# A change to a kernel

A Trainium2 kernel in Tile. Each change is traced through the code before it is run; then its result is given, and at the end why.

## The reference

~~~python
import math
import jax, jax.numpy as jnp
from jax import lax
import numpy as np
D_MODEL = 1024
BATCH = 1
SEQ = 512
DEPTH = 2
N_MIXERS = 2
N_RET = (DEPTH + 1) // 2
N_LRU = DEPTH // 2
RET_HEADS = D_MODEL // 256
RET_DK = 256
RET_DV = 2 * RET_DK
RET_QK_W = RET_HEADS * RET_DK
RET_V_W = RET_HEADS * RET_DV
RET_CHUNK = 128
ROPE_BASE = 10000.0
LRU_WIDTH = 1536
LRU_BLOCK = 256
LRU_BLOCKS = LRU_WIDTH // LRU_BLOCK
LRU_CONV = 4
LRU_C = 8.0
D_FF = ((8 * D_MODEL // 3 + 255) // 256) * 256
NORM_EPS = 1e-6
kernel_name = "hybrid_retention_rglru_sandwich"
def rms_norm(x, g):
    xf = x.astype(jnp.float32)
    y = xf * lax.rsqrt(jnp.mean(xf * xf, axis=-1, keepdims=True) + NORM_EPS)
    return (y * g.astype(jnp.float32)).astype(x.dtype)
def rope(x, pos):
    half = x.shape[-1] // 2
    inv = 1.0 / (ROPE_BASE ** (jnp.arange(half, dtype=jnp.float32) / half))
    ang = pos.astype(jnp.float32)[:, None] * inv[None, :]
    cos = jnp.cos(ang)[None, :, None, :]
    sin = jnp.sin(ang)[None, :, None, :]
    x1, x2 = x[..., :half], x[..., half:]
    return jnp.concatenate([x1 * cos - x2 * sin, x1 * sin + x2 * cos], axis=-1)
def retention_mixer(x, w_in, w_out):
    B, S, _ = x.shape
    H, DK, DV, C = RET_HEADS, RET_DK, RET_DV, RET_CHUNK
    N = S // C
    proj = x @ w_in
    q, k, v, g = jnp.split(proj, [RET_QK_W, 2 * RET_QK_W, 2 * RET_QK_W + RET_V_W], axis=-1)
    pos = jnp.arange(S)
    q = rope(q.reshape(B, S, H, DK).astype(jnp.float32), pos)
    k = rope(k.reshape(B, S, H, DK).astype(jnp.float32), pos) * (DK ** -0.5)
    v = v.reshape(B, S, H, DV).astype(jnp.float32)
    log_gamma = jnp.log1p(-jnp.exp2(-5.0 - jnp.arange(H, dtype=jnp.float32)))
    idx = jnp.arange(C, dtype=jnp.float32)
    rel = idx[:, None] - idx[None, :]
    causal = rel >= 0
    decay = jnp.where(causal[None],
                      jnp.exp(jnp.where(causal, rel, 0.0)[None] * log_gamma[:, None, None]),
                      0.0)
    q_decay = jnp.exp((idx[:, None] + 1.0) * log_gamma[None, :])
    k_decay = jnp.exp((C - 1.0 - idx[:, None]) * log_gamma[None, :])
    chunk_decay = jnp.exp(C * log_gamma)
    qc = q.reshape(B, N, C, H, DK)
    kc = k.reshape(B, N, C, H, DK)
    vc = v.reshape(B, N, C, H, DV)
    scores = jnp.einsum('bnqhd,bnkhd->bnhqk', qc, kc) * decay[None, None]
    intra = jnp.einsum('bnhqk,bnkhe->bnqhe', scores, vc)
    def step(state, inp):
        qi, ki, vi = inp
        out = jnp.einsum('bchd,bhde->bche', qi, state) * q_decay[None, :, :, None]
        state = state * chunk_decay[None, :, None, None] + jnp.einsum(
            'bchd,bche->bhde', ki * k_decay[None, :, :, None], vi)
        return state, out
    state0 = jnp.zeros((B, H, DK, DV), jnp.float32)
    _, inter = lax.scan(step, state0, (qc.transpose(1, 0, 2, 3, 4),
                                       kc.transpose(1, 0, 2, 3, 4),
                                       vc.transpose(1, 0, 2, 3, 4)))
    o = (intra + inter.transpose(1, 0, 2, 3, 4)).reshape(B, S, H, DV)
    mu = jnp.mean(o, axis=-1, keepdims=True)
    oc = o - mu
    o = oc * lax.rsqrt(jnp.mean(oc * oc, axis=-1, keepdims=True) + NORM_EPS)
    o = o.reshape(B, S, RET_V_W).astype(x.dtype) * jax.nn.silu(g)
    return o @ w_out
def rglru_mixer(x, w_in, conv_w, conv_b, gate_w, gate_b, a_param, w_out):
    B, S, _ = x.shape
    proj = x @ w_in
    y_branch, u = jnp.split(proj, 2, axis=-1)
    y_branch = jax.nn.gelu(y_branch, approximate=True)
    u = lax.conv_general_dilated(
        u, conv_w[:, None, :], window_strides=(1,), padding=[(LRU_CONV - 1, 0)],
        dimension_numbers=('NWC', 'WIO', 'NWC'), feature_group_count=LRU_WIDTH) + conv_b
    ub = u.reshape(B, S, LRU_BLOCKS, LRU_BLOCK)
    gates = jnp.einsum('bsnk,gnkj->gbsnj', ub, gate_w) + gate_b[:, None, None]
    gates = jax.nn.sigmoid(gates.astype(jnp.float32)).reshape(2, B, S, LRU_WIDTH)
    r, i = gates[0], gates[1]
    log_a = -LRU_C * r * jax.nn.softplus(-a_param.astype(jnp.float32))
    a = jnp.exp(log_a)
    mult = jnp.sqrt(-jnp.expm1(2.0 * log_a))
    b = mult * (i * u.astype(jnp.float32))
    def combine(lhs, rhs):
        a1, b1 = lhs
        a2, b2 = rhs
        return a1 * a2, a2 * b1 + b2
    _, h = lax.associative_scan(combine, (a, b), axis=1)
    return (h.astype(x.dtype) * y_branch) @ w_out
def swiglu_ffn(x, w_in, w_out):
    gate, up = jnp.split(x @ w_in, 2, axis=-1)
    return (jax.nn.silu(gate) * up) @ w_out
def setup_inputs(seed: int = 0) -> dict:
    key = jax.random.key(seed)
    ks = jax.random.split(key, 16)
    f32 = jnp.float32
    def normal(k, shape, fan_in):
        return jax.random.normal(k, shape, f32) * (fan_in ** -0.5)
    x = jax.random.normal(ks[0], (BATCH, SEQ, D_MODEL), f32)
    ret_w_in = normal(ks[1], (N_RET, D_MODEL, 2 * RET_QK_W + 2 * RET_V_W), D_MODEL)
    ret_w_out = normal(ks[2], (N_RET, RET_V_W, D_MODEL), RET_V_W)
    lru_w_in = normal(ks[3], (N_LRU, D_MODEL, 2 * LRU_WIDTH), D_MODEL)
    lru_conv_w = normal(ks[4], (N_LRU, LRU_CONV, LRU_WIDTH), LRU_CONV)
    lru_conv_b = 0.01 * jax.random.normal(ks[5], (N_LRU, LRU_WIDTH), f32)
    lru_gate_w = normal(ks[6], (N_LRU, 2, LRU_BLOCKS, LRU_BLOCK, LRU_BLOCK), LRU_BLOCK)
    lru_gate_b = 0.01 * jax.random.normal(ks[7], (N_LRU, 2, LRU_BLOCKS, LRU_BLOCK), f32)
    a0 = jax.random.uniform(ks[8], (N_LRU, LRU_WIDTH), f32, minval=0.9, maxval=0.999)
    lru_a_param = jnp.log(a0) - jnp.log1p(-a0)
    lru_w_out = normal(ks[9], (N_LRU, LRU_WIDTH, D_MODEL), LRU_WIDTH)
    norm_g = 1.0 + 0.02 * jax.random.normal(ks[10], (DEPTH, 4, D_MODEL), f32)
    ffn_w_in = normal(ks[11], (DEPTH, D_MODEL, 2 * D_FF), D_MODEL)
    ffn_w_out = normal(ks[12], (DEPTH, D_FF, D_MODEL), D_FF)
    return {"x": x, "ret_w_in": ret_w_in, "ret_w_out": ret_w_out,
            "lru_w_in": lru_w_in, "lru_conv_w": lru_conv_w, "lru_conv_b": lru_conv_b,
            "lru_gate_w": lru_gate_w, "lru_gate_b": lru_gate_b, "lru_a_param": lru_a_param,
            "lru_w_out": lru_w_out, "norm_g": norm_g,
            "ffn_w_in": ffn_w_in, "ffn_w_out": ffn_w_out}
def reference(x, ret_w_in, ret_w_out, lru_w_in, lru_conv_w, lru_conv_b, lru_gate_w,
              lru_gate_b, lru_a_param, lru_w_out, norm_g, ffn_w_in, ffn_w_out):
    for layer in range(DEPTH):
        j = layer // N_MIXERS
        h = rms_norm(x, norm_g[layer, 0])
        if layer % N_MIXERS == 0:
            m = retention_mixer(h, ret_w_in[j], ret_w_out[j])
        else:
            m = rglru_mixer(h, lru_w_in[j], lru_conv_w[j], lru_conv_b[j], lru_gate_w[j],
                            lru_gate_b[j], lru_a_param[j], lru_w_out[j])
        x = x + rms_norm(m, norm_g[layer, 1])
        f = swiglu_ffn(rms_norm(x, norm_g[layer, 2]), ffn_w_in[layer], ffn_w_out[layer])
        x = x + rms_norm(f, norm_g[layer, 3])
    return x
_drawn_inputs = setup_inputs
def setup_inputs(seed=0):
    import zlib
    import numpy as np
    out = dict(_drawn_inputs(seed))
    spreads = {}
    factors = {'lru_gate_b': 22.854}
    for name, (base, spread) in spreads.items():
        noise = np.random.default_rng([zlib.crc32(name.encode()), seed]).standard_normal(out[name].shape)
        drawn = base * np.exp(spread * noise) if base else spread * noise
        out[name] = __import__('jax').numpy.asarray(drawn.astype(out[name].dtype))
    for name, factor in factors.items():
        out[name] = (out[name] * factor).astype(out[name].dtype)
    return out
~~~

## The kernel

This version passes the check below.

~~~python
from contextlib import ExitStack
import numpy as np
import concourse.bass as bass
import concourse.tile as tile
from concourse import mybir
from concourse._compat import with_exitstack
F32 = mybir.dt.float32
F32R = mybir.dt.float32r
I32 = mybir.dt.int32
AF = mybir.ActivationFunctionType
ALU = mybir.AluOpType
P = 128
S = 512
D = 1024
KD = D // P
HEADS = 4
RW = 1536
NB = 6
DFF = 2816
KF = DFF // P
EPS = 1e-6
GAMMA_L0 = -5.0
BIG = 66
WRAW = 3
WBUF = 6
FIRST = 3
FULL = ((0, S),)
HALVES = ((0, S // 2), (S // 2, S))
@with_exitstack
def trunk(ctx: ExitStack, tc: tile.TileContext, t: dict):
    nc = tc.nc
    act, dve, pool, pe = nc.scalar, nc.vector, nc.gpsimd, nc.tensor
    cp = ctx.enter_context(tc.tile_pool(name="cp", bufs=1))
    bp = ctx.enter_context(tc.tile_pool(name="bp", bufs=BIG))
    wp = ctx.enter_context(tc.tile_pool(name="wp", bufs=WBUF))
    sp = ctx.enter_context(tc.tile_pool(name="sp", bufs=2))
    pp = ctx.enter_context(tc.tile_pool(name="pp", bufs=6, space=bass.MemoryType.PSUM))
    def big(name, dt=F32):
        return bp.tile([P, S], dt, tag="big", name=name)
    def acc(name):
        return pp.tile([P, S], F32, tag="acc", name=name)
    def aux(name):
        return pp.tile([P, S], F32, tag="aux", name=name, bufs=2)
    def chunk(src, cols, name):
        raw = wp.tile([P, 1024], F32, tag="raw", name=f"wr_{name}", bufs=WRAW)
        hi = wp.tile([P, 1024], F32R, tag="whi", name=f"wh_{name}")
        lo = wp.tile([P, 1024], F32R, tag="wlo", name=f"wl_{name}")
        nc.sync.dma_start(raw[:, :cols], src)
        act.copy(hi[:, :cols], raw[:, :cols])
        dve.tensor_tensor(lo[:, :cols], raw[:, :cols], hi[:, :cols].bitcast(F32), op=ALU.subtract)
        return hi, lo
    def mm3(out, l, r, first, last):
        (lh, ll), (rh, rl) = l, r
        pe.matmul(out, lhsT=lh, rhs=rh, start=first, stop=False)
        pe.matmul(out, lhsT=lh, rhs=rl, start=False, stop=False)
        pe.matmul(out, lhsT=ll, rhs=rh, start=False, stop=last)
    def weights(name, w, K):
        return [chunk(w[:, c:min(c + 4, K)].rearrange("p k m -> p (k m)"), 256 * (min(c + 4, K) - c), f"{name}_{c}")
                for c in range(0, K, 4)]
    def products(ps, cks, K, X, a, b):
        for c in range(0, K, 4):
            hi, lo = cks[c // 4]
            for m in range(2):
                for k in range(c, min(c + 4, K)):
                    o = (k - c) * 256 + m * P
                    mm3(ps[m][:, a:b], (hi[:, o:o + P], lo[:, o:o + P]),
                        (X[k][0][:, a:b], X[k][1][:, a:b]), k == 0, k == K - 1)
    def groups(names, ws, K, X, spans=FULL):
        cks = [weights(n, w, K) for n, w in zip(names, ws)]
        pss = [[acc(f"ps_{n}_{m}") for m in range(2)] for n in names]
        for a, b in spans:
            for ps, ck in zip(pss, cks):
                products(ps, ck, K, X, a, b)
        return pss
    ident = cp.tile([P, P], F32, name="ident")
    nc.sync.dma_start(ident, t["ident"])
    ones_sq = cp.tile([P, P], F32, name="ones_sq")
    pool.memset(ones_sq, 1.0)
    ng = cp.tile([P, 8, KD], F32, name="ng")
    nc.sync.dma_start(ng, t["norm_g"])
    def rchain(ssq, a, b, n, name, out):
        nt = (b - a) // P
        ps = aux(f"st_{name}_{a}")
        for i in range(nt):
            pe.matmul(ps[:, i:i + 1], lhsT=ssq[:, a + i * P:a + (i + 1) * P], rhs=ones_sq[:, 0:1], start=True, stop=True)
        m = sp.tile([P, 4], F32, tag="m", name=f"m_{name}_{a}")[:, :nt]
        y = sp.tile([P, 4], F32, tag="y", name=f"y_{name}_{a}", bufs=4)[:, :nt]
        ti = sp.tile([P, 4], I32, tag="ti", name=f"ti_{name}_{a}")[:, :nt]
        tm = sp.tile([P, 4], F32, tag="tm", name=f"tm_{name}_{a}")[:, :nt]
        dve.tensor_scalar(out=m, in0=ps[:, :nt], scalar1=1.0 / n, scalar2=EPS, op0=ALU.mult, op1=ALU.add)
        dve.tensor_scalar(out=ti, in0=m.bitcast(I32), scalar1=1, scalar2=None, op0=ALU.logical_shift_right)
        dve.tensor_scalar(out=y.bitcast(I32), in0=ti, scalar1=-1, scalar2=0x5F3759DF, op0=ALU.mult, op1=ALU.add)
        dve.tensor_scalar(out=m, in0=m, scalar1=-0.5, scalar2=None, op0=ALU.mult)
        for _ in range(3):
            dve.tensor_tensor(tm, y, y, op=ALU.mult)
            dve.tensor_tensor(tm, tm, m, op=ALU.mult)
            dve.scalar_tensor_tensor(out=y, in0=tm, scalar=1.5, in1=y, op0=ALU.add, op1=ALU.mult)
        pr = aux(f"rb_{name}_{a}")
        for i in range(nt):
            dg = sp.tile([P, P], F32, tag="dg", name=f"dg_{name}_{a}_{i}", bufs=4)
            dve.tensor_scalar(out=dg, in0=ident, scalar1=y[:, i:i + 1], scalar2=None, op0=ALU.mult)
            pe.matmul(pr[:, i * P:(i + 1) * P], lhsT=ones_sq, rhs=dg, start=True, stop=True)
        if out is not None:
            act.copy(out[:, a:b], pr[:, :b - a])
        return pr, y
    def split(src, name, a=0, b=S, into=None):
        hi, lo = into or (big(f"{name}_hi", F32R), big(f"{name}_lo", F32R))
        act.copy(hi[:, a:b], src[:, a:b])
        dve.tensor_tensor(lo[:, a:b], src[:, a:b], hi[:, a:b].bitcast(F32), op=ALU.subtract)
        return hi, lo
    class Pre:
        def __init__(self, gi, name):
            self.gi, self.name = gi, name
            self.X = [None] * KD
            self.ssq = None
            self.rb = big(f"rb_{name}")
            self.cols = {}
        def add(self, j, x, a, b):
            if self.X[j] is None:
                self.X[j] = (big(f"X{self.name}_{j}h", F32R), big(f"X{self.name}_{j}l", F32R))
            hi, lo = self.X[j]
            g = ng[:, self.gi, j:j + 1]
            act.activation(hi[:, a:b], x[:, a:b], AF.Copy, scale=g)
            dve.scalar_tensor_tensor(out=lo[:, a:b], in0=x[:, a:b], scalar=g, in1=hi[:, a:b].bitcast(F32), op0=ALU.mult, op1=ALU.subtract)
            if j == 0:
                if self.ssq is None:
                    self.ssq = big(f"pssq_{self.name}")
                act.square(self.ssq[:, a:b], x[:, a:b])
            else:
                sq = big(f"psq_{self.name}_{j}_{a}")
                act.square(sq[:, a:b], x[:, a:b])
                pool.tensor_tensor(self.ssq[:, a:b], self.ssq[:, a:b], sq[:, a:b], op=ALU.add)
            if j == KD - 1:
                _, y = rchain(self.ssq, a, b, D, f"pre{self.name}", self.rb)
                for i in range((b - a) // P):
                    self.cols[a // P + i] = y[:, i:i + 1]
    def out_proj(name, w, K, H, gi, x_src, pre, out=None):
        yg = [big(f"y{name}_{j}") for j in range(KD)]
        xs = [None] * KD
        for j in range(KD):
            xs[j] = x_src(j)
        st = big(f"ssq_{name}")
        def tile_done(j, ps, a, b):
            if j == 0:
                act.square(st[:, a:b], ps[:, a:b])
            else:
                sq = big(f"sq_{name}_{j}_{a}")
                act.square(sq[:, a:b], ps[:, a:b])
                dve.tensor_tensor(st[:, a:b], st[:, a:b], sq[:, a:b], op=ALU.add)
            act.activation(yg[j][:, a:b], ps[:, a:b], AF.Copy, scale=ng[:, gi, j:j + 1])
        for g in range(KD // 2):
            last = g == KD // 2 - 1
            cks = weights(f"{name}{g}", w[g], K)
            for a, b in HALVES if last else FULL:
                ps = [acc(f"ps_{name}{g}_{m}_{a}") for m in range(2)]
                products(ps, cks, K, H, a, b)
                for m in range(2):
                    tile_done(2 * g + m, ps[m], a, b)
                if not last:
                    continue
                pr, _ = rchain(st, a, b, D, f"post{name}", None)
                for j in range(KD):
                    dve.tensor_tensor(yg[j][:, a:b], yg[j][:, a:b], pr[:, :b - a], op=ALU.mult)
                    dve.tensor_tensor(yg[j][:, a:b], yg[j][:, a:b], xs[j][:, a:b], op=ALU.add)
                    if pre is not None:
                        pre.add(j, yg[j], a, b)
                    else:
                        nc.sync.dma_start(out[j * P:(j + 1) * P, a:b], yg[j][:, a:b])
        return yg
    pre0 = Pre(0, "r")
    def load_x(j):
        x = big(f"x_{j}")
        nc.sync.dma_start(x, t["x"][j * P:(j + 1) * P])
        return x
    for j in range(KD):
        pre0.add(j, load_x(j), 0, S)
    X = pre0.X
    rb = pre0.rb
    cosr, sinr = big("cosr"), big("sinr")
    for tb, src in ((cosr, "cos"), (sinr, "sin")):
        raw = big(f"{src}_raw")
        nc.sync.dma_start(raw, t[src])
        dve.tensor_tensor(tb, raw, rb, op=ALU.mult)
    def rope(ps, name):
        a, b, c = big(f"{name}_a"), big(f"{name}_b"), big(f"{name}_c")
        dve.tensor_tensor(a, ps[0], cosr, op=ALU.mult)
        dve.tensor_tensor(b, ps[1], sinr, op=ALU.mult)
        dve.tensor_tensor(a, a, b, op=ALU.subtract)
        dve.tensor_tensor(b, ps[0], sinr, op=ALU.mult)
        dve.tensor_tensor(c, ps[1], cosr, op=ALU.mult)
        dve.tensor_tensor(b, b, c, op=ALU.add)
        return split(a, f"{name}1"), split(b, f"{name}2")
    Hf = []
    for h in range(HEADS):
        dec = sp.tile([P, 640], F32, tag="dec", name=f"dec_{h}", bufs=1)
        nc.sync.dma_start(dec, t["decay"][h])
        for ps in groups([f"q{h}"], [t["w_q"][h]], KD, X):
            q = rope(ps, f"q{h}")
        for ps in groups([f"k{h}"], [t["w_k"][h]], KD, X):
            k = rope(ps, f"k{h}")
        pv = [acc(f"pv{h}_{i}") for i in range(4)]
        for c in range(4):
            hi, lo = chunk(t["w_v"][h][:, 2 * c:2 * c + 2].rearrange("p k m -> p (k m)"), 1024, f"v{h}_{c}")
            for i in range(4):
                for kk in range(2):
                    kt = 2 * c + kk
                    mm3(pv[i], (X[kt][0][:, i * P:(i + 1) * P], X[kt][1][:, i * P:(i + 1) * P]),
                        (hi[:, kk * 512:(kk + 1) * 512], lo[:, kk * 512:(kk + 1) * 512]), kt == 0, kt == KD - 1)
        V = []
        for i in range(4):
            vs = big(f"vs{h}_{i}")
            sm = sp.tile([P, 1], F32, tag="sm", name=f"sm{h}_{i}", bufs=4)
            act.activation(vs, pv[i], AF.Copy, scale=pre0.cols[i], accum_out=sm)
            nm = sp.tile([P, 1], F32, tag="nm", name=f"nm{h}_{i}", bufs=4)
            dve.tensor_scalar(out=nm, in0=sm, scalar1=-1.0 / 512, scalar2=None, op0=ALU.mult)
            vh, vl = big(f"v{h}_{i}h", F32R), big(f"v{h}_{i}l", F32R)
            act.activation(vh, vs, AF.Identity, bias=nm)
            dve.scalar_tensor_tensor(out=vl, in0=vs, scalar=nm, in1=vh.bitcast(F32), op0=ALU.add, op1=ALU.subtract)
            V.append((vh, vl))
        Sc = []
        sh = [big(f"s{h}_{i}h", F32R) for i in range(3)]
        sl = [big(f"s{h}_{i}l", F32R) for i in range(3)]
        for i in range(4):
            q0 = min(i * P, 256)
            n = S - q0
            ps = acc(f"psc{h}_{i}")
            for d in range(2):
                mm3(ps[:, :n], (k[d][0][:, i * P:(i + 1) * P], k[d][1][:, i * P:(i + 1) * P]),
                    (q[d][0][:, q0:], q[d][1][:, q0:]), d == 0, d == 1)
            sf = big(f"sf{h}_{i}")
            d0 = P + q0 - i * P
            dve.tensor_tensor(sf[:, :n], ps[:, :n], dec[:, d0:d0 + n], op=ALU.mult)
            o = 256 if i == 3 else 0
            hi, lo = sh[min(i, 2)][:, o:o + n], sl[min(i, 2)][:, o:o + n]
            act.copy(hi, sf[:, :n])
            dve.tensor_tensor(lo, sf[:, :n], hi.bitcast(F32), op=ALU.subtract)
            Sc.append((hi, lo, q0, n))
        sg = []
        for g in range(2):
            for ps in groups([f"g{h}_{g}"], [t["w_g"][2 * h + g]], KD, X):
                for m in range(2):
                    gr = big(f"sg{h}_{2 * g + m}")
                    dve.tensor_tensor(gr, ps[m], rb, op=ALU.mult)
                    act.activation(gr, gr, AF.Silu)
                    sg.append(gr)
        ssq = None
        for e in range(4):
            ps = acc(f"pav{h}_{e}")
            for i in range(4):
                hi, lo, q0, n = Sc[i]
                mm3(ps[:, q0:], (V[i][0][:, e * P:(e + 1) * P], V[i][1][:, e * P:(e + 1) * P]), (hi, lo), i == 0, i == 3)
            sq = big(f"osq{h}_{e}")
            act.square(sq, ps)
            if ssq is None:
                ssq = sq
            else:
                pool.tensor_tensor(ssq, ssq, sq, op=ALU.add)
            dve.tensor_tensor(sg[e], ps, sg[e], op=ALU.mult)
        pr, _ = rchain(ssq, 0, S, 512, f"gn{h}", None)
        for e in range(4):
            dve.tensor_tensor(sg[e], sg[e], pr, op=ALU.mult)
            Hf.append(sg[e])
    H = [split(x, f"Hr{i}") for i, x in enumerate(Hf)]
    pre = Pre(2, "f0")
    x1 = out_proj("ro", t["w_ro"], 16, H, 1, load_x, pre)
    def ffn(layer, pre, x, nxt, out=None):
        X, rb = pre.X, pre.rb
        H = []
        for g0, n in [(0, FIRST)] + [(g, 1) for g in range(FIRST, KF)]:
            gs = range(g0, g0 + n)
            pss = groups([f"fi{layer}_{g}" for g in gs], [t["w_fi"][layer * KF + g] for g in gs], KD, X, HALVES if n > 1 else FULL)
            for g, ps in zip(gs, pss):
                gr, ur = big(f"gr{layer}_{g}"), big(f"ur{layer}_{g}")
                dve.tensor_tensor(gr, ps[0], rb, op=ALU.mult)
                dve.tensor_tensor(ur, ps[1], rb, op=ALU.mult)
                act.activation(gr, gr, AF.Silu)
                dve.tensor_tensor(gr, gr, ur, op=ALU.mult)
                H.append(split(gr, f"Hf{layer}_{g}"))
        return out_proj(f"fo{layer}_", t["w_fo"][4 * layer:4 * layer + 4], KF, H, 4 * layer + 3, lambda j: x[j], nxt, out)
    pre2 = Pre(4, "l")
    x2 = ffn(0, pre, x1, pre2)
    X, rb = pre2.X, pre2.rb
    NT = RW // P
    lv = cp.tile([P, 8, NT], F32, name="lv")
    nc.sync.dma_start(lv, t["lru_v"])
    ab = cp.tile([P, NT], F32, name="ab")
    e = cp.tile([P, NT], F32, name="e")
    s = cp.tile([P, NT], F32, name="s")
    s2 = cp.tile([P, NT], F32, name="s2")
    ap_ = lv[:, 7]
    act.activation(ab, ap_, AF.Abs)
    act.activation(e, ab, AF.Exp, scale=-1.0)
    dve.tensor_scalar(out=s, in0=e, scalar1=2.0, scalar2=None, op0=ALU.add)
    dve.reciprocal(s, s)
    dve.tensor_tensor(s, s, e, op=ALU.mult)
    dve.tensor_tensor(s2, s, s, op=ALU.mult)
    dve.tensor_scalar(out=e, in0=s2, scalar1=2.0 / 17, scalar2=2.0 / 15, op0=ALU.mult, op1=ALU.add)
    for n in (13, 11, 9, 7, 5, 3, 1):
        dve.tensor_tensor(e, e, s2, op=ALU.mult)
        dve.tensor_scalar(out=e, in0=e, scalar1=2.0 / n, scalar2=None, op0=ALU.add)
    dve.tensor_tensor(e, e, s, op=ALU.mult)
    dve.tensor_scalar(out=ab, in0=ap_, scalar1=-1.0, scalar2=0.0, op0=ALU.mult, op1=ALU.max)
    dve.tensor_tensor(e, e, ab, op=ALU.add)
    n8 = cp.tile([P, NT], F32, name="n8")
    p4 = cp.tile([P, NT], F32, name="p4")
    dve.tensor_scalar(out=n8, in0=e, scalar1=-8.0, scalar2=None, op0=ALU.mult)
    dve.tensor_scalar(out=p4, in0=e, scalar1=4.0, scalar2=None, op0=ALU.mult)
    H, GY, U, HS = [None] * NT, {}, {}, {}
    def y_branch(blk, ps):
        for m in range(2):
            ct = 2 * blk + m
            y = big(f"yb{ct}")
            dve.tensor_tensor(y, ps[m], rb, op=ALU.mult)
            act.activation(y, y, AF.Gelu_apprx_tanh)
            GY[ct] = y
    def u_branch(blk, ps):
        for m in range(2):
            ct = 2 * blk + m
            up = sp.tile([P, S + 3], F32, tag="up", name=f"up{ct}")
            pool.memset(up[:, 0:3], 0.0)
            dve.tensor_tensor(up[:, 3:], ps[m], rb, op=ALU.mult)
            u = big(f"u{ct}")
            act.activation(u, up[:, 3:], AF.Identity, bias=lv[:, 4, ct:ct + 1], scale=lv[:, 3, ct:ct + 1])
            for w in range(3):
                dve.scalar_tensor_tensor(out=u, in0=up[:, w:w + S], scalar=lv[:, w, ct:ct + 1], in1=u, op0=ALU.mult, op1=ALU.add)
            U[ct] = (u, split(u, f"us{ct}"))
    def recurrence(blk):
        hi, lo = chunk(t["w_lg"][blk], 1024, f"lg{blk}")
        gates = {}
        for gt in range(2):
            for m in range(2):
                ct = 2 * blk + m
                ps = acc(f"pg{blk}_{gt}_{m}")
                for kk in range(2):
                    o = (kk * 2 + gt) * 256 + m * P
                    mm3(ps, (hi[:, o:o + P], lo[:, o:o + P]), U[2 * blk + kk][1], kk == 0, kk == 1)
                gg = big(f"gate{blk}_{gt}_{m}")
                act.activation(gg, ps, AF.Sigmoid, bias=lv[:, 5 + gt, ct:ct + 1])
                gates[gt, m] = gg
        ws = []
        for m in range(2):
            ct = 2 * blk + m
            w = big(f"w{ct}")
            act.activation(w, gates[0, m], AF.Tanh, scale=p4[:, ct:ct + 1])
            ws.append(w)
        for m in range(2):
            ct = 2 * blk + m
            act.activation(gates[0, m], gates[0, m], AF.Exp, scale=n8[:, ct:ct + 1])
        for m in range(2):
            act.activation(ws[m], ws[m], AF.Sqrt)
        for m in range(2):
            ct = 2 * blk + m
            a, i, w, u = gates[0, m], gates[1, m], ws[m], U[ct][0]
            dve.tensor_tensor(i, i, u, op=ALU.mult)
            dve.scalar_tensor_tensor(out=w, in0=a, scalar=1.0, in1=w, op0=ALU.add, op1=ALU.mult)
            dve.tensor_tensor(i, i, w, op=ALU.mult)
            dve.tensor_tensor_scan(u, a, i, 0.0, op0=ALU.mult, op1=ALU.add)
            HS[ct] = u
    def merge(blk):
        for ct in (2 * blk, 2 * blk + 1):
            dve.tensor_tensor(GY[ct], GY[ct], HS[ct], op=ALU.mult)
            H[ct] = split(GY[ct], f"Hl{ct}")
    for blk, ps in enumerate(groups([f"y{g}" for g in range(FIRST)], [t["w_li"][g] for g in range(FIRST)], KD, X, HALVES)):
        y_branch(blk, ps)
    for blk in range(NB):
        for ps in groups([f"u{blk}"], [t["w_li"][NB + blk]], KD, X):
            u_branch(blk, ps)
        if blk:
            recurrence(blk - 1)
            merge(blk - 1)
        if FIRST <= blk + 2 < NB:
            for ps in groups([f"y{blk + 2}"], [t["w_li"][blk + 2]], KD, X):
                y_branch(blk + 2, ps)
    recurrence(NB - 1)
    merge(NB - 1)
    pre3 = Pre(6, "f1")
    x3 = out_proj("lo", t["w_lo"], NT, H, 5, lambda j: x2[j], pre3)
    ffn(1, pre3, x3, None, t["out"])
def _tiles(w, groups):
    K, M = w.shape
    return np.ascontiguousarray(w.reshape(K // P, P, groups, M // groups).transpose(2, 1, 0, 3))
def _cols(v):
    v = np.asarray(v)
    return np.ascontiguousarray(np.moveaxis(v.reshape(*v.shape[:-1], -1, P), -1, 0))
def kernel(x, ret_w_in, ret_w_out, lru_w_in, lru_conv_w, lru_conv_b, lru_gate_w, lru_gate_b, lru_a_param, lru_w_out, norm_g, ffn_w_in, ffn_w_out):
    import concourse.bacc as bacc
    from concourse.bass_utils import run_bass_kernel_spmd
    f = np.float32
    inv = f(1.0) / (f(10000.0) ** (np.arange(P, dtype=f) / f(P)))
    ang = np.arange(S, dtype=f)[None, :] * inv[:, None]
    lg = np.log1p(-np.exp2(f(GAMMA_L0) - np.arange(HEADS, dtype=f))).astype(np.float64)
    rel = np.arange(640)[None, :] - P - np.arange(P)[:, None]
    decay = np.where(rel >= 0, np.exp(np.maximum(rel, 0)[None] * lg[:, None, None]) / 16.0, 0.0).astype(f)
    wi = np.asarray(ret_w_in)[0]
    fi = np.asarray(ffn_w_in).reshape(2, KD, P, 2, KF, P).transpose(0, 4, 2, 1, 3, 5)
    fo = np.asarray(ffn_w_out)
    lgw = np.asarray(lru_gate_w)[0].reshape(2, NB, 2, P, 256).transpose(1, 3, 2, 0, 4)
    arrays = {
        "x": np.asarray(x)[0].T,
        "w_q": _tiles(wi[:, :1024], 4),
        "w_k": _tiles(wi[:, 1024:2048], 4),
        "w_v": _tiles(wi[:, 2048:4096], 4),
        "w_g": _tiles(wi[:, 4096:], 8),
        "w_ro": _tiles(np.asarray(ret_w_out)[0], 4),
        "w_fi": fi.reshape(2 * KF, P, KD, 256),
        "w_fo": np.concatenate([_tiles(fo[0], 4), _tiles(fo[1], 4)]),
        "w_li": _tiles(np.asarray(lru_w_in)[0], 12),
        "w_lg": lgw.reshape(NB, P, 1024),
        "w_lo": _tiles(np.asarray(lru_w_out)[0], 4),
        "norm_g": _cols(np.asarray(norm_g).reshape(8, D)),
        "lru_v": np.concatenate([_cols(np.asarray(lru_conv_w)[0]), _cols(lru_conv_b), _cols(np.asarray(lru_gate_b)[0].reshape(2, RW)), _cols(lru_a_param)], axis=1),
        "cos": np.cos(ang),
        "sin": np.sin(ang),
        "decay": decay,
        "ident": np.eye(P, dtype=f),
    }
    nc = bacc.Bacc("TRN2", target_bir_lowering=False, num_devices=1)
    ins, t = {}, {}
    for name, a in arrays.items():
        a = np.ascontiguousarray(a)
        ins[f"in_{name}"] = a
        t[name] = nc.dram_tensor(f"in_{name}", a.shape, F32, kind="ExternalInput").ap()
    t["out"] = nc.dram_tensor("out_x", (D, S), F32, kind="ExternalOutput").ap()
    with tile.TileContext(nc) as tc:
        trunk(tc, t)
    r = run_bass_kernel_spmd(nc, [ins], core_ids=[0])
    return np.ascontiguousarray(r.results[0]["out_x"].T)[None]
~~~

## The check

Each version is built for the chip and then run in the instruction-level simulator with its race detector on. The run must end, and the outputs must be finite and agree with the reference within bounds. A version can fail by a data race, a semaphore race, a deadlock, NaN or inf, wrong values, a read of memory that it has not written, or a refusal by the build. The simulator fills memory that was never written with NaN and refuses most reads of bytes that still belong to an earlier tile. Tile gives a tile its slot at its first write; tiles of one tag take their slots in the order in which the code first writes them, while other ready work may be reordered; a deadlock over slots is found when the kernel is built.

## Change 1, to the kernel above

~~~diff
--- before.py
+++ after.py
@@ -1,3 +1,4 @@
+import heapq
 from contextlib import ExitStack
 import numpy as np
 import concourse.bass as bass
@@ -19,10 +20,16 @@
 DFF = 2816
 KF = DFF // P
 EPS = 1e-6
+W_R = 2200
+W_S = 2500
+W_P = 12000
+PRIO = 400
 GAMMA_L0 = -5.0
+LRU_ORDER = [(x[:-1], int(x[-1])) for x in "y0 y1 y2 u0 u1 lg0 u2 lg1 u3 lg2 u4 lg3 y3 u5 lg4 y4 y5 lg5".split()]
 BIG = 66
 WRAW = 3
 WBUF = 6
+AHEAD = 3
 FIRST = 3
 FULL = ((0, S),)
 HALVES = ((0, S // 2), (S // 2, S))
@@ -41,68 +48,114 @@
         return pp.tile([P, S], F32, tag="acc", name=name)
     def aux(name):
         return pp.tile([P, S], F32, tag="aux", name=name, bufs=2)
-    def chunk(src, cols, name):
-        raw = wp.tile([P, 1024], F32, tag="raw", name=f"wr_{name}", bufs=WRAW)
-        hi = wp.tile([P, 1024], F32R, tag="whi", name=f"wh_{name}")
-        lo = wp.tile([P, 1024], F32R, tag="wlo", name=f"wl_{name}")
-        nc.sync.dma_start(raw[:, :cols], src)
-        act.copy(hi[:, :cols], raw[:, :cols])
-        dve.tensor_tensor(lo[:, :cols], raw[:, :cols], hi[:, :cols].bitcast(F32), op=ALU.subtract)
-        return hi, lo
+    order, where, ready = [], {}, {}
+    def plan(name, w, K):
+        for c in range(0, K, 4):
+            n = min(4, K - c)
+            where[name, c] = len(order)
+            order.append((w[:, c:c + n].rearrange("p k m -> p (k m)"), 256 * n, f"{name}_{c}"))
+    def plan_flat(name, parts):
+        for c, src in enumerate(parts):
+            where[name, c] = len(order)
+            order.append((src, 1024, f"{name}_{c}"))
+    def chunk(name, c):
+        i = where[name, c]
+        for j in range(len(ready), min(i + 1 + AHEAD, len(order))):
+            src, cols, nm = order[j]
+            raw = wp.tile([P, 1024], F32, tag="raw", name=f"wr_{nm}", bufs=WRAW)
+            hi = wp.tile([P, 1024], F32R, tag="whi", name=f"wh_{nm}")
+            lo = wp.tile([P, 1024], F32R, tag="wlo", name=f"wl_{nm}")
+            nc.sync.dma_start(raw[:, :cols], src)
+            act.copy(hi[:, :cols], raw[:, :cols])
+            dve.tensor_tensor(lo[:, :cols], raw[:, :cols], hi[:, :cols].bitcast(F32), op=ALU.subtract)
+            ready[j] = hi, lo
+        return ready[i]
+    class Later:
+        def __init__(self):
+            self.now, self.queue, self.n = 0, [], 0
+        def after(self, ns, fn):
+            heapq.heappush(self.queue, (self.now + ns, self.n, fn))
+            self.n += 1
+        def pop(self):
+            due, _, fn = heapq.heappop(self.queue)
+            self.now = max(self.now, due)
+            fn()
+        def step(self, ns):
+            end = self.now + ns
+            while self.queue and self.queue[0][0] <= end:
+                self.pop()
+            self.now = end
+        def until(self, cond):
+            while not cond():
+                self.pop()
+    later = Later()
     def mm3(out, l, r, first, last):
         (lh, ll), (rh, rl) = l, r
         pe.matmul(out, lhsT=lh, rhs=rh, start=first, stop=False)
         pe.matmul(out, lhsT=lh, rhs=rl, start=False, stop=False)
         pe.matmul(out, lhsT=ll, rhs=rh, start=False, stop=last)
-    def weights(name, w, K):
-        return [chunk(w[:, c:min(c + 4, K)].rearrange("p k m -> p (k m)"), 256 * (min(c + 4, K) - c), f"{name}_{c}")
-                for c in range(0, K, 4)]
-    def products(ps, cks, K, X, a, b):
+        later.step(3 * out.shape[-1] * 0.42)
+    def products(ps, name, K, X, a, b):
         for c in range(0, K, 4):
-            hi, lo = cks[c // 4]
+            hi, lo = chunk(name, c)
             for m in range(2):
                 for k in range(c, min(c + 4, K)):
+                    later.until(lambda: X[k] is not None)
                     o = (k - c) * 256 + m * P
                     mm3(ps[m][:, a:b], (hi[:, o:o + P], lo[:, o:o + P]),
                         (X[k][0][:, a:b], X[k][1][:, a:b]), k == 0, k == K - 1)
-    def groups(names, ws, K, X, spans=FULL):
-        cks = [weights(n, w, K) for n, w in zip(names, ws)]
+    def group(name, X):
+        ps = [acc(f"ps_{name}_{m}") for m in range(2)]
+        products(ps, name, KD, X, 0, S)
+        return ps
+    def first_groups(names, pre, done):
         pss = [[acc(f"ps_{n}_{m}") for m in range(2)] for n in names]
-        for a, b in spans:
-            for ps, ck in zip(pss, cks):
-                products(ps, ck, K, X, a, b)
-        return pss
+        for i, (a, b) in enumerate(HALVES):
+            later.until(lambda: pre.there > i)
+            for k, (ps, n) in enumerate(zip(pss, names)):
+                products(ps, n, KD, pre.X, a, b)
+                if i == 1 and k < len(names) - 1:
+                    pass
+        later.until(lambda: pre.scaled > 1)
+        for k, ps in enumerate(pss):
+            done(k, ps)
     ident = cp.tile([P, P], F32, name="ident")
     nc.sync.dma_start(ident, t["ident"])
     ones_sq = cp.tile([P, P], F32, name="ones_sq")
     pool.memset(ones_sq, 1.0)
     ng = cp.tile([P, 8, KD], F32, name="ng")
     nc.sync.dma_start(ng, t["norm_g"])
-    def rchain(ssq, a, b, n, name, out):
+    def rchain(ssq, a, b, n, name, then, wait):
         nt = (b - a) // P
-        ps = aux(f"st_{name}_{a}")
-        for i in range(nt):
-            pe.matmul(ps[:, i:i + 1], lhsT=ssq[:, a + i * P:a + (i + 1) * P], rhs=ones_sq[:, 0:1], start=True, stop=True)
-        m = sp.tile([P, 4], F32, tag="m", name=f"m_{name}_{a}")[:, :nt]
-        y = sp.tile([P, 4], F32, tag="y", name=f"y_{name}_{a}", bufs=4)[:, :nt]
-        ti = sp.tile([P, 4], I32, tag="ti", name=f"ti_{name}_{a}")[:, :nt]
-        tm = sp.tile([P, 4], F32, tag="tm", name=f"tm_{name}_{a}")[:, :nt]
-        dve.tensor_scalar(out=m, in0=ps[:, :nt], scalar1=1.0 / n, scalar2=EPS, op0=ALU.mult, op1=ALU.add)
-        dve.tensor_scalar(out=ti, in0=m.bitcast(I32), scalar1=1, scalar2=None, op0=ALU.logical_shift_right)
-        dve.tensor_scalar(out=y.bitcast(I32), in0=ti, scalar1=-1, scalar2=0x5F3759DF, op0=ALU.mult, op1=ALU.add)
-        dve.tensor_scalar(out=m, in0=m, scalar1=-0.5, scalar2=None, op0=ALU.mult)
-        for _ in range(3):
-            dve.tensor_tensor(tm, y, y, op=ALU.mult)
-            dve.tensor_tensor(tm, tm, m, op=ALU.mult)
-            dve.scalar_tensor_tensor(out=y, in0=tm, scalar=1.5, in1=y, op0=ALU.add, op1=ALU.mult)
-        pr = aux(f"rb_{name}_{a}")
-        for i in range(nt):
-            dg = sp.tile([P, P], F32, tag="dg", name=f"dg_{name}_{a}_{i}", bufs=4)
-            dve.tensor_scalar(out=dg, in0=ident, scalar1=y[:, i:i + 1], scalar2=None, op0=ALU.mult)
-            pe.matmul(pr[:, i * P:(i + 1) * P], lhsT=ones_sq, rhs=dg, start=True, stop=True)
-        if out is not None:
-            act.copy(out[:, a:b], pr[:, :b - a])
-        return pr, y
+        def sums():
+            ps = aux(f"st_{name}_{a}")
+            for i in range(nt):
+                pe.matmul(ps[:, i:i + 1], lhsT=ssq[:, a + i * P:a + (i + 1) * P], rhs=ones_sq[:, 0:1], start=True, stop=True)
+            m = sp.tile([P, 4], F32, tag="m", name=f"m_{name}_{a}")[:, :nt]
+            y = sp.tile([P, 4], F32, tag="y", name=f"y_{name}_{a}", bufs=4)[:, :nt]
+            ti = sp.tile([P, 4], I32, tag="ti", name=f"ti_{name}_{a}")[:, :nt]
+            tm = sp.tile([P, 4], F32, tag="tm", name=f"tm_{name}_{a}")[:, :nt]
+            with tc.high_priority(offset=PRIO):
+                dve.tensor_scalar(out=m, in0=ps[:, :nt], scalar1=1.0 / n, scalar2=EPS, op0=ALU.mult, op1=ALU.add)
+                dve.tensor_scalar(out=ti, in0=m.bitcast(I32), scalar1=1, scalar2=None, op0=ALU.logical_shift_right)
+                dve.tensor_scalar(out=y.bitcast(I32), in0=ti, scalar1=-1, scalar2=0x5F3759DF, op0=ALU.mult, op1=ALU.add)
+                dve.tensor_scalar(out=m, in0=m, scalar1=-0.5, scalar2=None, op0=ALU.mult)
+                for _ in range(3):
+                    dve.tensor_tensor(tm, y, y, op=ALU.mult)
+                    dve.tensor_tensor(tm, tm, m, op=ALU.mult)
+                    dve.scalar_tensor_tensor(out=y, in0=tm, scalar=1.5, in1=y, op0=ALU.add, op1=ALU.mult)
+                dgs = []
+                for i in range(nt):
+                    dg = sp.tile([P, P], F32, tag="dg", name=f"dg_{name}_{a}_{i}", bufs=4)
+                    dve.tensor_scalar(out=dg, in0=ident, scalar1=y[:, i:i + 1], scalar2=None, op0=ALU.mult)
+                    dgs.append(dg)
+            def spread():
+                pr = aux(f"rb_{name}_{a}")
+                for i in range(nt):
+                    pe.matmul(pr[:, i * P:(i + 1) * P], lhsT=ones_sq, rhs=dgs[i], start=True, stop=True)
+                then(pr, y)
+            later.after(W_R, spread)
+        later.after(wait, sums)
     def split(src, name, a=0, b=S, into=None):
         hi, lo = into or (big(f"{name}_hi", F32R), big(f"{name}_lo", F32R))
         act.copy(hi[:, a:b], src[:, a:b])
@@ -115,6 +168,7 @@
             self.ssq = None
             self.rb = big(f"rb_{name}")
             self.cols = {}
+            self.there = self.scaled = 0
         def add(self, j, x, a, b):
             if self.X[j] is None:
                 self.X[j] = (big(f"X{self.name}_{j}h", F32R), big(f"X{self.name}_{j}l", F32R))
@@ -131,10 +185,14 @@
                 act.square(sq[:, a:b], x[:, a:b])
                 pool.tensor_tensor(self.ssq[:, a:b], self.ssq[:, a:b], sq[:, a:b], op=ALU.add)
             if j == KD - 1:
-                _, y = rchain(self.ssq, a, b, D, f"pre{self.name}", self.rb)
-                for i in range((b - a) // P):
-                    self.cols[a // P + i] = y[:, i:i + 1]
-    def out_proj(name, w, K, H, gi, x_src, pre, out=None):
+                def then(pr, y):
+                    act.copy(self.rb[:, a:b], pr[:, :b - a])
+                    for i in range((b - a) // P):
+                        self.cols[a // P + i] = y[:, i:i + 1]
+                    self.scaled += 1
+                self.there += 1
+                rchain(self.ssq, a, b, D, f"pre{self.name}", then, W_P)
+    def out_proj(name, K, H, gi, x_src, pre, out=None):
         yg = [big(f"y{name}_{j}") for j in range(KD)]
         xs = [None] * KD
         for j in range(KD):
@@ -148,17 +206,8 @@
                 act.square(sq[:, a:b], ps[:, a:b])
                 dve.tensor_tensor(st[:, a:b], st[:, a:b], sq[:, a:b], op=ALU.add)
             act.activation(yg[j][:, a:b], ps[:, a:b], AF.Copy, scale=ng[:, gi, j:j + 1])
-        for g in range(KD // 2):
-            last = g == KD // 2 - 1
-            cks = weights(f"{name}{g}", w[g], K)
-            for a, b in HALVES if last else FULL:
-                ps = [acc(f"ps_{name}{g}_{m}_{a}") for m in range(2)]
-                products(ps, cks, K, H, a, b)
-                for m in range(2):
-                    tile_done(2 * g + m, ps[m], a, b)
-                if not last:
-                    continue
-                pr, _ = rchain(st, a, b, D, f"post{name}", None)
+        def finish(a, b):
+            def then(pr, _):
                 for j in range(KD):
                     dve.tensor_tensor(yg[j][:, a:b], yg[j][:, a:b], pr[:, :b - a], op=ALU.mult)
                     dve.tensor_tensor(yg[j][:, a:b], yg[j][:, a:b], xs[j][:, a:b], op=ALU.add)
@@ -166,6 +215,20 @@
                         pre.add(j, yg[j], a, b)
                     else:
                         nc.sync.dma_start(out[j * P:(j + 1) * P, a:b], yg[j][:, a:b])
+            rchain(st, a, b, D, f"post{name}", then, W_S)
+        n_full = KD // 2 - (2 if K <= 12 else 1)
+        for g in range(n_full):
+            ps = [acc(f"ps_{name}{g}_{m}") for m in range(2)]
+            products(ps, f"{name}{g}", K, H, 0, S)
+            for m in range(2):
+                tile_done(2 * g + m, ps[m], 0, S)
+        for a, b in HALVES:
+            for g in range(n_full, KD // 2):
+                ps = [acc(f"ps_{name}{g}_{m}_{a}") for m in range(2)]
+                products(ps, f"{name}{g}", K, H, a, b)
+                for m in range(2):
+                    tile_done(2 * g + m, ps[m], a, b)
+            finish(a, b)
         return yg
     pre0 = Pre(0, "r")
     def load_x(j):
@@ -177,10 +240,29 @@
     X = pre0.X
     rb = pre0.rb
     cosr, sinr = big("cosr"), big("sinr")
-    for tb, src in ((cosr, "cos"), (sinr, "sin")):
-        raw = big(f"{src}_raw")
-        nc.sync.dma_start(raw, t[src])
-        dve.tensor_tensor(tb, raw, rb, op=ALU.mult)
+    for h in range(HEADS):
+        plan(f"q{h}", t["w_q"][h], KD)
+        plan(f"k{h}", t["w_k"][h], KD)
+        plan_flat(f"v{h}", [t["w_v"][h][:, 2 * c:2 * c + 2].rearrange("p k m -> p (k m)") for c in range(4)])
+        for g in range(2):
+            plan(f"g{h}_{g}", t["w_g"][2 * h + g], KD)
+    for g in range(4):
+        plan(f"ro{g}", t["w_ro"][g], 16)
+    for g in range(KF):
+        plan(f"fi0_{g}", t["w_fi"][g], KD)
+    for g in range(4):
+        plan(f"fo0_{g}", t["w_fo"][g], KF)
+    for kind, g in LRU_ORDER:
+        if kind == "lg":
+            plan_flat(f"lg{g}", [t["w_lg"][g]])
+        else:
+            plan(f"{kind}{g}", t["w_li"][g + (NB if kind == "u" else 0)], KD)
+    for g in range(4):
+        plan(f"lo{g}", t["w_lo"][g], 12)
+    for g in range(KF):
+        plan(f"fi1_{g}", t["w_fi"][KF + g], KD)
+    for g in range(4):
+        plan(f"fo1_{g}", t["w_fo"][4 + g], KF)
     def rope(ps, name):
         a, b, c = big(f"{name}_a"), big(f"{name}_b"), big(f"{name}_c")
         dve.tensor_tensor(a, ps[0], cosr, op=ALU.mult)
@@ -190,17 +272,25 @@
         dve.tensor_tensor(c, ps[1], cosr, op=ALU.mult)
         dve.tensor_tensor(b, b, c, op=ALU.add)
         return split(a, f"{name}1"), split(b, f"{name}2")
-    Hf = []
+    Hf, H = [], [None] * 16
     for h in range(HEADS):
         dec = sp.tile([P, 640], F32, tag="dec", name=f"dec_{h}", bufs=1)
         nc.sync.dma_start(dec, t["decay"][h])
-        for ps in groups([f"q{h}"], [t["w_q"][h]], KD, X):
-            q = rope(ps, f"q{h}")
-        for ps in groups([f"k{h}"], [t["w_k"][h]], KD, X):
-            k = rope(ps, f"k{h}")
+        psq = group(f"q{h}", X)
+        if h:
+            q = rope(psq, f"q{h}")
+        psk = group(f"k{h}", X)
+        if not h:
+            later.until(lambda: pre0.scaled)
+            for tb, src in ((cosr, "cos"), (sinr, "sin")):
+                raw = big(f"{src}_raw")
+                nc.sync.dma_start(raw, t[src])
+                dve.tensor_tensor(tb, raw, rb, op=ALU.mult)
+            q = rope(psq, f"q{h}")
+        k = rope(psk, f"k{h}")
         pv = [acc(f"pv{h}_{i}") for i in range(4)]
         for c in range(4):
-            hi, lo = chunk(t["w_v"][h][:, 2 * c:2 * c + 2].rearrange("p k m -> p (k m)"), 1024, f"v{h}_{c}")
+            hi, lo = chunk(f"v{h}", c)
             for i in range(4):
                 for kk in range(2):
                     kt = 2 * c + kk
@@ -237,12 +327,11 @@
             Sc.append((hi, lo, q0, n))
         sg = []
         for g in range(2):
-            for ps in groups([f"g{h}_{g}"], [t["w_g"][2 * h + g]], KD, X):
-                for m in range(2):
-                    gr = big(f"sg{h}_{2 * g + m}")
-                    dve.tensor_tensor(gr, ps[m], rb, op=ALU.mult)
-                    act.activation(gr, gr, AF.Silu)
-                    sg.append(gr)
+            for m, ps in enumerate(group(f"g{h}_{g}", X)):
+                gr = big(f"sg{h}_{2 * g + m}")
+                dve.tensor_tensor(gr, ps, rb, op=ALU.mult)
+                act.activation(gr, gr, AF.Silu)
+                sg.append(gr)
         ssq = None
         for e in range(4):
             ps = acc(f"pav{h}_{e}")
@@ -256,27 +345,31 @@
             else:
                 pool.tensor_tensor(ssq, ssq, sq, op=ALU.add)
             dve.tensor_tensor(sg[e], ps, sg[e], op=ALU.mult)
-        pr, _ = rchain(ssq, 0, S, 512, f"gn{h}", None)
-        for e in range(4):
-            dve.tensor_tensor(sg[e], sg[e], pr, op=ALU.mult)
-            Hf.append(sg[e])
-    H = [split(x, f"Hr{i}") for i, x in enumerate(Hf)]
+        def then(pr, _, sg=sg, h=h):
+            for e in range(4):
+                dve.tensor_tensor(sg[e], sg[e], pr, op=ALU.mult)
+                Hf.append(sg[e])
+                if h == HEADS - 1:
+                    H[4 * h + e] = split(sg[e], f"Hr{4 * h + e}")
+        rchain(ssq, 0, S, 512, f"gn{h}", then, W_S)
+    for i in range(12):
+        H[i] = split(Hf[i], f"Hr{i}")
     pre = Pre(2, "f0")
-    x1 = out_proj("ro", t["w_ro"], 16, H, 1, load_x, pre)
+    x1 = out_proj("ro", 16, H, 1, load_x, pre)
     def ffn(layer, pre, x, nxt, out=None):
         X, rb = pre.X, pre.rb
         H = []
-        for g0, n in [(0, FIRST)] + [(g, 1) for g in range(FIRST, KF)]:
-            gs = range(g0, g0 + n)
-            pss = groups([f"fi{layer}_{g}" for g in gs], [t["w_fi"][layer * KF + g] for g in gs], KD, X, HALVES if n > 1 else FULL)
-            for g, ps in zip(gs, pss):
-                gr, ur = big(f"gr{layer}_{g}"), big(f"ur{layer}_{g}")
-                dve.tensor_tensor(gr, ps[0], rb, op=ALU.mult)
-                dve.tensor_tensor(ur, ps[1], rb, op=ALU.mult)
-                act.activation(gr, gr, AF.Silu)
-                dve.tensor_tensor(gr, gr, ur, op=ALU.mult)
-                H.append(split(gr, f"Hf{layer}_{g}"))
-        return out_proj(f"fo{layer}_", t["w_fo"][4 * layer:4 * layer + 4], KF, H, 4 * layer + 3, lambda j: x[j], nxt, out)
+        def done(g, ps):
+            gr, ur = big(f"gr{layer}_{g}"), big(f"ur{layer}_{g}")
+            dve.tensor_tensor(gr, ps[0], rb, op=ALU.mult)
+            dve.tensor_tensor(ur, ps[1], rb, op=ALU.mult)
+            act.activation(gr, gr, AF.Silu)
+            dve.tensor_tensor(gr, gr, ur, op=ALU.mult)
+            H.append(split(gr, f"Hf{layer}_{g}"))
+        first_groups([f"fi{layer}_{g}" for g in range(FIRST)], pre, done)
+        for g in range(FIRST, KF):
+            done(g, group(f"fi{layer}_{g}", X))
+        return out_proj(f"fo{layer}_", KF, H, 4 * layer + 3, lambda j: x[j], nxt, out)
     pre2 = Pre(4, "l")
     x2 = ffn(0, pre, x1, pre2)
     X, rb = pre2.X, pre2.rb
@@ -325,7 +418,7 @@
                 dve.scalar_tensor_tensor(out=u, in0=up[:, w:w + S], scalar=lv[:, w, ct:ct + 1], in1=u, op0=ALU.mult, op1=ALU.add)
             U[ct] = (u, split(u, f"us{ct}"))
     def recurrence(blk):
-        hi, lo = chunk(t["w_lg"][blk], 1024, f"lg{blk}")
+        hi, lo = chunk(f"lg{blk}", 0)
         gates = {}
         for gt in range(2):
             for m in range(2):
@@ -360,21 +453,20 @@
         for ct in (2 * blk, 2 * blk + 1):
             dve.tensor_tensor(GY[ct], GY[ct], HS[ct], op=ALU.mult)
             H[ct] = split(GY[ct], f"Hl{ct}")
-    for blk, ps in enumerate(groups([f"y{g}" for g in range(FIRST)], [t["w_li"][g] for g in range(FIRST)], KD, X, HALVES)):
-        y_branch(blk, ps)
-    for blk in range(NB):
-        for ps in groups([f"u{blk}"], [t["w_li"][NB + blk]], KD, X):
-            u_branch(blk, ps)
-        if blk:
-            recurrence(blk - 1)
-            merge(blk - 1)
-        if FIRST <= blk + 2 < NB:
-            for ps in groups([f"y{blk + 2}"], [t["w_li"][blk + 2]], KD, X):
-                y_branch(blk + 2, ps)
-    recurrence(NB - 1)
-    merge(NB - 1)
+    first_groups([f"y{g}" for g in range(FIRST)], pre2, y_branch)
+    for kind, blk in LRU_ORDER[FIRST:]:
+        if kind == "y":
+            y_branch(blk, group(f"y{blk}", X))
+        elif kind == "u":
+            u_branch(blk, group(f"u{blk}", X))
+        else:
+            recurrence(blk)
+            if 2 * blk in GY:
+                merge(blk)
+        if kind == "y" and 2 * blk in HS:
+            merge(blk)
     pre3 = Pre(6, "f1")
-    x3 = out_proj("lo", t["w_lo"], NT, H, 5, lambda j: x2[j], pre3)
+    x3 = out_proj("lo", NT, H, 5, lambda j: x2[j], pre3)
     ffn(1, pre3, x3, None, t["out"])
 def _tiles(w, groups):
     K, M = w.shape
@@ -422,6 +514,7 @@
         t[name] = nc.dram_tensor(f"in_{name}", a.shape, F32, kind="ExternalInput").ap()
     t["out"] = nc.dram_tensor("out_x", (D, S), F32, kind="ExternalOutput").ap()
     with tile.TileContext(nc) as tc:
-        trunk(tc, t)
+        with tc.manual_schedule(engines={mybir.EngineType.PE}):
+            trunk(tc, t)
     r = run_bass_kernel_spmd(nc, [ins], core_ids=[0])
     return np.ascontiguousarray(r.results[0]["out_x"].T)[None]
~~~

### Trace

1. The hunks in order.
 - Constants `W_R`, `W_S`, `W_P`, `PRIO`, `LRU_ORDER`, `AHEAD = 3` are added; no memory is touched.
 - `chunk` now reads a global `order` and prefetches three chunks (tags `raw` 3 slots, `whi`/`wlo` 6 slots).
 - Class `Later` is a build-time queue; `mm3` advances its clock.
 - `products` fetches chunks itself; `groups` becomes `group` and `first_groups` (tag `acc`, 6 banks).
 - `rchain` is split into deferred `sums` and `spread` (tag `aux`, 2 banks; `m`, `y`, `ti`, `tm`, `dg`).
 - `Pre` gains `there` and `scaled`; `out_proj` defers its normalisation through `finish`.
 - `plan` calls list all weights; heads, `ffn` and the LRU loop use the new calls.
 - `trunk` runs under `tc.manual_schedule` for the tensor engine.

2. Weight order. Does consumption match `order`? For each head, q, k, v and two g groups are planned and used in that order, then `ro`, `fi0`, `fo0`, the LRU list, `lo`, `fi1`, `fo1`. `LRU_ORDER[FIRST:]` starts at u0, after y0 to y2 in `first_groups`. `x[:-1]` turns "lg0" into "lg". The orders agree.

3. Weight slots. In a plain group there are one current and three prefetched chunks, 4 of 6 slots. `first_groups` holds 3 names × 2 chunks = 6 chunks over both halves. Reading chunk base+5 in the first half emits the load of base+6 to base+8.
 - Could `whi` of base+6 wait for ever on base+0? base+0 is last read by the second half, whose matmuls need only base+0 to base+5. `ready` already holds those, so `range(len(ready), ...)` is empty on the second pass.
 - base+6 is first consumed by `fi0_3`, later in tensor order. The wait ends. `raw` holds exactly base+6 to base+8.
 - For `fo`, K=22 gives 6 chunks for the one halved group; for `lo`, two groups of 3 chunks give 6 again; `ro` has 4. All fit the same argument.

4. PSUM in head 0. `psq` (2) and `psk` (2) are live before `rope(psq, ...)`, and `pv` needs 4: 8 against 6. The third `pv` waits on the q rope, which needs `rb`. `later.until(lambda: pre0.scaled)` emits the `spread` matmuls before any `pv` matmul, so tensor order does not block it.

5. `aux` and `dg`. The post chain of half 1 and the pre chain of half 0 can overlap: for `fo`, half 1 takes 44 × 322 = about 14,200 ns, so post sums come near 16,700, and pre sums at about 4,700 + 12,000 = 16,700. That makes two `st` tiles in 2 banks and 2 + 2 `dg` tiles in 4 slots. Each `st` is freed by the vector read into `m`, which depends on no later matmul. `y` has 4 slots, of which pre0's stays live through head 3; the rest turn over. No cycle appears.

6. `big`, 66 slots. In `fo0`: H 44, x1 8, yg 8, st 1, a square 1 = 62; `pre.add` then wants 16 X tiles and more. These wait on H tiles freed by half 1's matmuls, which need no X. The pre `sums` matmuls come after those matmuls (16,700 against 14,200), so the in-order tensor queue does not stand in front of the releases. In the FFN at g=20: X 16 + H 40 + x 8 + rb 1 + gr, ur = 67. `ur` waits one slot, and group 21 frees X[0] without needing `ur`. In the LRU, the largest trip is lg4: 25 + H 16 + U 12 + gates and w 6 = 59.

7. Deferred values in the retention part. `H[i] = split(Hf[i], ...)` for i below 12 needs heads 0 to 2 popped; head 3 advances the clock by far more than 4,700 ns. H[12] to H[15] are set in head 3's `then`, and `later.until(lambda: X[k] is not None)` guards their first read. `sg` and `h` are bound as defaults, so the late call uses the right head.

8. LRU merges. lg0 to lg2 find `GY` set. lg3 precedes y3, so y3 merges block 3 by `2 * blk in HS`; y4 merges block 4; lg5 merges block 5. Every H is written once before `lo`.

9. Pre synchronisation. Half 0 products wait on `pre.there > 0`, half 1 on `pre.there > 1`, and `done` on `pre.scaled > 1`. These `until` loops pop the post chain that the preceding `out_proj` left queued. So after `ro`, `fo0` and `lo`, the deferred work of the second half is emitted by the next `first_groups`.

10. What drains the queue after `fo1`? The only callers of `pop` are `step`, called from `mm3`, and `until`. Follow `ffn(1, pre3, x3, None, t["out"])`.
 - Half (0, 256): `finish(0, 256)` queues `sums` at T0 + 2,500. Half 1's products advance about 14,200 ns, so `sums`, `spread` at about 4,700 and `then` run, and `nc.sync.dma_start(out[j * P:(j + 1) * P, a:b], ...)` is emitted for columns 0 to 255.
 - Half (256, 512): the last `mm3` has been issued, `tile_done` runs for j = 6 and 7, then `finish(256, 512)` executes `rchain(st, a, b, D, f"post{name}", then, W_S)`, which ends in `later.after(wait, sums)`. That only pushes to the heap.
 - `out_proj` then does `return yg`, `ffn` returns, and the next line is `def _tiles`. No `mm3`, `step` or `until` follows, and `Later` has no closing method.

11. Could another line write those columns? The only store to `out` is inside `then`. In the code before, `rchain` ran in place and the store followed for both halves. Now `sums`, `spread`, the two vector operations per tile and 8 stores for columns 256 to 511 are never traced. Thus half of `out_x`, [1024, 256] values, has no writer in the program.

12. What shows first? The build sees a shorter but consistent program: `st` and `yg` of the second half are written and simply not read. No instruction reads the unwritten DRAM columns; they are the external output. Never-written memory holds NaN in this simulator, so the run ends and the result carries NaN in tokens 256 to 511.

13. Weighing. Slots, banks and chunk order close. The missing drain after the last `finish` is certain on every schedule. The forecast is a run that ends with a non-finite output. Wrong finite values would need an output buffer that starts as zeros, which is less likely given the NaN fill.

Verdict before the run: it produces NaN or inf (chance of passing: 3 in 100).

### Result

The version produced NaN or inf.

~~~text
output 0 (1, 512, 1024): relative error nan (under 2e-2 is asked for); farthest at (0, 256, 0): nan for 0.8849291801452637; 262144 of 524288 elements are not finite
~~~

## Trying a fix

Steps 10 and 11 found this fault: nothing pops the chain that the last `finish(256, 512)` queues. The message fits: 262144 non-finite elements are 1024 features times 256 tokens, and (0, 256, 0) is the first of them. A repair must empty the queue after layer 1's `ffn`.

~~~diff
--- before.py
+++ after.py
@@ -469,4 +469,5 @@
     x3 = out_proj("lo", NT, H, 5, lambda j: x2[j], pre3)
     ffn(1, pre3, x3, None, t["out"])
+    later.until(lambda: not later.queue)
 def _tiles(w, groups):
     K, M = w.shape
~~~

The loop pops `sums`, which queues `spread`; popping that runs `then` and emits the eight missing stores. With `pre` equal to None nothing more is queued, so the loop ends. The new work needs two `aux` banks, two `dg` slots and no `big` tile, and follows every product on the tensor queue. The remaining risk is a wrong value in the finite half that the NaN error hid, which the earlier steps make unlikely. Chance of passing: 93 in 100.

The patched version passed the check.

The pass confirms that popping the queue at the end emits the missing stores and that no wrong finite value was hidden; the patched version was not run on a chip. The patch cures the fault and gives up nothing of the change. "A repair must empty the queue after layer 1's `ffn`" is too narrow: the same loop inside that call's `out_proj`, after its `finish` calls, would also emit the stores.

## Why change 1 failed

The deciding rule comes from the code: a deferred closure emits instructions only when it is popped, and only `step` and `until` pop. The first half was safe because the second half's products advance the clock past its chain. Before the change `rchain` ran in place and each half was stored in the same loop trip. A chip would be harmed too, since no instruction of the failing program writes those bytes.

The trace in hindsight. Step 10 decided it, and step 11 gave the exact size of the loss.

Step 3 is false in "Reading chunk base+5 in the first half emits the load of base+6 to base+8": reading base+3 emits base+6, base+4 emits base+7, and base+5 emits base+8 alone.

Step 12 is false in "`st` and `yg` of the second half are written and simply not read": `dve.tensor_tensor(st[:, a:b], st[:, a:b], sq[:, a:b], op=ALU.add)` reads `st` as it accumulates; what goes unread is its final sum and the `yg` columns of that half.

Step 4 is false in "`later.until(lambda: pre0.scaled)` emits the `spread` matmuls before any `pv` matmul": they do come before, but `sums` falls due at 12,000 ns and `spread` at 14,200, inside the `k0` group (10,322 to 20,644 ns), so `step` has popped both and this `until` pops nothing.

Step 9 is false in "These `until` loops pop the post chain that the preceding `out_proj` left queued": that chain's `spread` falls due 4,700 ns after `finish`, and the first half of `first_groups` is 48 `mm3` calls, about 15,483 ns, so `step` pops it there. Its conclusion, that the next `first_groups` emits this work, is true.

None of these touches the cause. The output comparison shows that the failing version's build and run ended, and the patched version passed, which settles the slot and bank deadlock doubts of steps 3 to 6 for both.

To carry over. When a change turns inline emission into a build-time queue that later calls drain, check what drains the entries pushed after the last such call, above all those holding the final output stores.
